# A change to a kernel

A Trainium2 kernel in raw Bass. Each change is traced through the code before it is run; then its result is given, and at the end why.

## The inputs

From the reference program:

~~~python
D_MODEL = 1024
BATCH = 1
SEQ = 256
DEPTH = 2
N_MEM = 256
HEAD_DIM = 64
MIX_WIDTH = 3 * D_MODEL // 4
MIX_HEADS = MIX_WIDTH // HEAD_DIM
MEM_HEADS = 4
MEM_WIDTH = MEM_HEADS * HEAD_DIM
NSA_KV_GROUPS = 4
NSA_GROUP_SIZE = MIX_HEADS // NSA_KV_GROUPS
KV_WIDTH = NSA_KV_GROUPS * HEAD_DIM
CMP_BLOCK = 32
CMP_STRIDE = 16
CMP_HIDDEN = 2 * HEAD_DIM
SEL_BLOCK = 64
SEL_TOPN = 16
WINDOW = 512
NSA_Q_BLOCK = 64
FORCE_SCORE = 1.0e4
NSA_IN = MIX_WIDTH + 6 * KV_WIDTH + 3 * MIX_HEADS + MEM_WIDTH
DECAY_LORA = 64
ICLR_LORA = 64
GATE_LORA = 160
RW_SHIFT = 3 * MIX_WIDTH + DECAY_LORA + ICLR_LORA + GATE_LORA
RW_IN = RW_SHIFT + MEM_WIDTH
GN_EPS = 64e-5
FFN_HIDDEN = -(-8 * D_MODEL // (3 * 256)) * 256
N_NSA = (DEPTH + 1) // 2
N_RWKV = DEPTH // 2
RMS_EPS = 1e-6
NEG_INF = -1e30
DEPTH_2 = 1
CHUNK = 128
N_SGU_GROUPS = 8
SGU_WIDTH = D_MODEL
SGU_GROUP_DIM = SGU_WIDTH // N_SGU_GROUPS
N_HEADS = 8
HEAD_DIM_2 = 128
ATTN_WIDTH = N_HEADS * HEAD_DIM_2
Q_BLOCK = 128
def setup_inputs(seed=0):
    out = dict(first_inputs(seed))
    for name, value in second_inputs(seed + 1).items():
        if name != "x":
            out[name + "_2"] = value
    return out
def setup_inputs(seed=0):
    import zlib
    import numpy as np
    out = dict(_drawn_inputs(seed))
    spreads = {}
    factors = {'norm_mem': 7.099,
     'rw_w2': 50.981,
     'rw_k_k': 24.576,
     'rw_lnx_b': 14.573,
     'nsa_gate_b': 3.416,
     'rw_a2': 3.084,
     'rw_k_a': 6.412,
     'rw_lnx_w': 7.101}
    for name, (base, spread) in spreads.items():
        noise = np.random.default_rng([zlib.crc32(name.encode()), seed]).standard_normal(out[name].shape)
        drawn = base * np.exp(spread * noise) if base else spread * noise
        out[name] = __import__('jax').numpy.asarray(drawn.astype(out[name].dtype))
    for name, factor in factors.items():
        out[name] = (out[name] * factor).astype(out[name].dtype)
    return out
~~~

## The kernel

This version passes the check below. Parts that the changes do not touch are left out, as marked.

~~~python
import math
from contextlib import ExitStack
import numpy as np
import concourse.bass as bass
from concourse import mybir
F32 = mybir.dt.float32
F32R = mybir.dt.float32r
ALU = mybir.AluOpType
ACT = mybir.ActivationFunctionType
AX = mybir.AxisListType
P = 128
D = 1024
S = 256
QT = S // P
# ... lines 15 to 49 left out
def shape_constants():
# ... lines 51 to 53 left out
    parts["ident"] = (i == t)
# ... lines 55 to 65 left out
    for qt in range(QT):
# ... lines 67 to 75 left out
    for qt in range(QT):
# ... lines 77 to 102 left out
def build(nc, T, out, ctx):
    def sb(name, n):
        return ctx.enter_context(nc.sbuf_tensor(name, [P, n], F32))
    sems = {}
    def sem(name):
        if name not in sems:
            sems[name] = ctx.enter_context(nc.semaphore(name))
        return sems[name]
    CAT, cst_np = shape_constants()
    base = (nc.sbuf_base + 63) // 64 * 64
    fixed_at = [0]
    def place(name, n, at=None, dtype=F32):
# ... lines 115 to 119 left out
        assert base + 4 * (column + n) <= nc.sbuf_usable_end
        return nc.alloc_sbuf_tensor_at(name, [P, n], dtype, offset=base + 4 * column)[:, :]
# ... lines 122 to 133 left out
    kmem1 = place("kmem1", 2 * S)
# ... lines 135 to 157 left out
    def tiles(a):
        return a.rearrange("p (k t) -> p k t", t=S)
    HOMES = {"nsa": 48, "wo0": 0, "f0": 48, "z": 48, "wo1": 0, "f1": 48, "b2": 16, "wo2": 0, "f2": 48}
    def home(name):
        return tuple(tiles(act_pair[:, i * KT * S + HOMES[name]:(i + 1) * KT * S + HOMES[name]]) for i in range(2))
    fm_of = {name: home(name) for name in HOMES}
    hT = (tiles(hT_hi), tiles(hT_lo))
# ... lines 165 to 167 left out
    ident = C("ident")
# ... lines 169 to 171 left out
        o, _ = VEC[name]
# ... lines 173 to 230 left out
    mem_fm = tuple(tiles(place(f"mem_{part}", KT * S, MEM + m * KT * S, F32R)) for m, part in enumerate(("hi", "lo")))
# ... lines 232 to 291 left out
    q2, k2 = tiles(take(KT * S)), tiles(take(KT * S))
# ... lines 293 to 306 left out
    bank = [ctx.enter_context(nc.psum_tensor(f"bank{i}", [P, 512], F32)) for i in range(8)]
    number, uses, slots = {}, {}, []
    turn_of, fills, lower = [0, 0], [0] * 8, [3]
    def unit(name, banks=1, slot=None, upper=False, at=None):
        number[name] = len(number)
        uses[name] = []
        for n in range(banks):
            if at is not None:
                uses[name].append((at + n, fills[at + n]))
                fills[at + n] += 1
                continue
            b = 4 + turn_of[1] % 4 if upper else turn_of[0] % lower[0]
            turn_of[upper] += 1
            uses[name].append((b, fills[b]))
            fills[b] += 1
        if slot:
            slots.append((name, slot))
# ... lines 324 to 337 left out
        def loads(dst):
            d = dst.rearrange("p (k n) -> p k n", k=KT)
            for p in range(2):
                h, after = head_of(p, 2 * j), head_of(p, 2 * j + 1)
                if after == h + 1:
                    yield (d[:, :, p * P:(p + 1) * P], cols(w, h * DH, (h + 2) * DH))
                    continue
                for a, one in enumerate((h, after)):
                    yield (d[:, :, p * P + a * DH:p * P + (a + 1) * DH], cols(w, one * DH, (one + 1) * DH))
        return loads
    def ffn_units(tag, wa, a0, wb, b0, wo):
        for j in range(FT):
            unit(f"{tag}_in{j}", 1, slot_pair(wa, a0 + j * P, wb, b0 + j * P))
            if j == 0:
                unit(f"scale_{tag}", upper=True)
        for j in range(FT // 2):
            unit(f"{tag}_out{j}", 4 if j == 0 else 0, slot_rows(wo, j), upper=True)
        align()
    nsa = T["nsa_w_in"][0]
    MW = H * DH
    GL = MW + 6 * 256
    proj = {name: slot_cols(nsa, MW + j * 256, MW + (j + 1) * 256)
            for j, name in enumerate(("kc", "vc", "ks", "vs", "kw", "vw"))}
    proj |= {f"q{j}": slot_q(nsa, j) for j in range(3)}
    proj |= {"gl": slot_cols(nsa, GL, GL + 3 * H), "qm0": slot_cols(nsa, GL + 3 * H, GL + 3 * H + 256)}
    mem_w = {f"{n}mem{l}": slot_cols(T["w_mem_kv"][l], o, o + 256) for l in range(2) for n, o in (("k", 0), ("v", 256))}
    proj |= mem_w
    for name in ("q0", "q1", "ks", "vs", "gl", "kc", "glT", "vc", "q2", "kw", "hid0", "vw", "hid1",
                 "qm0", "kcb", "vcb", "kmem0", "cs0", "cs1", "vmem0"):
# ... lines 367 to 375 stand in the diff
    MEM_UNITS = ("kmem0", "vmem0", "kmem1", "vmem1")
    lower[0], turn_of[0] = 4, 0
    for j in range(4):
        unit(f"wo0_{j}", 4 if j == 0 else 0, slot_rows(T["w_o"][0], j))
    ffn_units("f0", T["w_ffn_in"][0], 0, T["w_ffn_in"][0], FFN, T["w_ffn_out"][0])
    rw = T["rw_w_in"][0]
    Z_ORDER = (9, 10, "qm1", 3, 4, 5, 0, 1, 2, 6, 7, 8)
    for j in Z_ORDER:
        if j == "qm1":
            unit("qm1", 1, slot_cols(rw, 2592, 2848))
        else:
            unit(f"z{j}", 1, slot_cols(rw, j * 256, j * 256 + (256 if j < 10 else P)))
        if j == 9:
            unit("scale_z", upper=True)
        if j == 3:
            for i in range(3):
                unit(f"w2_{i}"), unit(f"a2_{i}")
        if j == 5:
            for i in range(3):
                unit(f"g2_{i}")
        if j == 0:
            unit("kn")
        if j in (2, 7):
            for i in range(3):
                unit(f"kb_{i}" if j == 2 else f"bs_{i}")
    EARLY_Z, LATE_Z = 5, ["z0", "z1", "z2", "z6", "z7", "z8"]
    PR = range(2)
    SCORE_BLOCKS = [(j, p) for j in range(3) for p in range(2)]
    turn_t, turn_e = [0], [0]
# ... lines 405 to 408 left out
    def merge_unit(kind, pr, s, gi):
        if kind == "e":
            unit(f"e{pr}_{s}_{gi}", at=4 + turn_e[0] % 2 if pr else (4, 5, 3)[gi])
            turn_e[0] += 1
        else:
            unit(f"t{pr}_{s}_{gi}", at=turn_t[0] % 2 if pr else gi)
            turn_t[0] += 1
    def first_units(pr):
        for p in range(2):
            unit(f"y0{pr}_{p}", at=6 + p)
    def z_units(c):
        unit(f"z{c}c", 2, at=6)
    def u_units(c):
        unit(f"u{c}c_0", at=6), unit(f"u{c}c_1", at=7)
    def late_units(c):
        if c < 3:
            unit(f"h{c}c", at=2)
        unit(f"o{c}c", at=3)
# ... lines 427 to 435 left out
    def row_units(pr, parts):
        for w in parts:
            for h in range(2):
                unit(f"tr{pr}_{w}_{h}", 1, at=ROW_BANKS[pr, w][h])
    def score_units(pr, js):
        for j in js:
            for p in range(2):
                unit(f"sc{pr}_{j}_{p}", 1, at=SCORE_BANKS[pr, j][p])
    row_units(0, (0, 1))
    score_units(0, range(3))
    unit("crT", at=2)
# ... lines 447 to 460 left out
    def out_row(j):
        unit(f"wo1_{j}", 4 if j == 3 else 0, slot_rows(T["w_o"][1], j), at=4)
    for j in range(3):
        unit(f"gm_{j}")
    unit("gv")
    out_row(3)
    for j in range(3):
        unit(f"gr_{j}")
# ... lines 469 to 474 left out
    def block2_unit(name):
        a = SOURCE[name[:2]] + int(name[2]) * 256
        unit(name, 1, slot_cols(w2in, a, a + 256))
    for j in range(4):
        block2_unit(f"sv{j}")
        if j == 1:
            unit("scale_b", upper=True)
    unit("wsT0"), unit("wsT1")
    unit("sf", 1, slot_cols(w2in, 7168, 7176))
    for name in ("fq", "fk", "fv"):
        for j in range(4):
            block2_unit(f"{name}{j}")
            if name == "fq" and j == 0:
                unit("sfT")
            if name == "fk" and j == 1:
                unit("cc")
    FOX_FILL = ["su0", "su1", "su2", "su3", "ga0", "ga1", "ga2", "ga3", "gb0", "gb1"]
    for n, name in enumerate(FOX_FILL):
        block2_unit(name)
        if n in (4, 5):
            unit(f"sgu{2 * n - 8}"), unit(f"sgu{2 * n - 7}")
    block2_unit("gb2"), block2_unit("gb3")
    align()
    for j in range(4):
        unit(f"wo2_{j}", 4 if j == 0 else 0, slot_rows(T["w_out_2"][0], j))
# ... lines 500 to 521 left out
    def parts_of(name, raw, tiles):
        if name not in ("q0", "q1", "q2"):
            return [(raw, tiles)]
        heads = raw.rearrange("p (k s a d) -> p k a s d", s=2, a=2, d=DH)
        tiled = [t.rearrange("p (k a s d) -> p k a s d", s=2, a=2, d=DH) for t in tiles]
# ... lines 527 to 530 left out
    def bank_of(name, i=0):
        return bank[uses[name][i][0]]
    def filled(name):
        return unit_done, number[name] + 1
    def evacuated(name, i=0):
        b, before = uses[name][i]
        return bank_free[b], before + 1
    def counter(name):
        return {"step": name, "counts": {}, "last": None}
    def tick(own, name=None):
        name = name or own["step"]
        own["counts"][name] = own["counts"].get(name, 0) + 1
# ... lines 543 to 545 left out
        b, before = uses[name][i]
# ... lines 547 to 554 left out
    def head_parts(n):
        kind, i = heads[n]
        if kind == "mem1":
            k = kmem1[:, :].rearrange("p (g t) -> p g t", g=2)
# ... lines 559 to 581 left out
    score_bank = lambda n: bank[4 + n % 2]
    pt_bank = bank[6]
    o_bank = lambda n: bank[7]
    pair_o_bank = bank[3][:, 0:4 * DH].rearrange("p (h q d) -> p h q d", h=2, q=QT)
# ... lines 586 to 599 left out
    def _(sp):
# ... lines 601 to 628 left out
        for i in range(4):
            sp.wait_ge(sem("post_added"), 5 + i)
# ... lines 631 to 633 left out
        sp.wait_ge(sem("y_out"), 64)
    @block.gpsimd
    def _(pool):
        own = counter("pool_step")
        pool.memset(bn[:, 0:1], 1.0).then_inc(tick(own), 1)
        pool.memset(vec_rows, 0.0).then_inc(tick(own, "vec_zero"), 1)
        pool.memset(s_cmp.rearrange("p q r a n -> p (q r a n)"), 0.0).then_inc(tick(own, "pad_zero"), 1)
        for v in range(2):
            pool.wait_ge(*evacuated(("kc", "vc")[v]))
            for b in range(2):
                for p in range(2):
                    pool.dma_start(doubled[b * DH:(b + 1) * DH, v, :, p, :],
                                   kcvT[p * DH:(p + 1) * DH, v, :, :]).then_inc(sem(f"doubled_in{v}"), 16)
        pool.wait_ge(sem("csum_ready"), 1)
        pool.tensor_tensor(sg, csum, sg, ALU.subtract).then_inc(tick(own, "cexc_ready"), 1)
        for pr in PR:
            pool.wait_ge(*evacuated(f"sc{pr}_2_1"))
            for li, s in enumerate(MERGES):
                for gi in range(3):
                    n = len(MERGES) * pr + li
                    if n >= 2:
                        pool.wait_ge(*filled(f"e{(n - 2) // len(MERGES)}_{MERGES[(n - 2) % len(MERGES)]}_{gi}"))
                    pool.tensor_tensor(
                        cms[n % 2][gi], sc(pr, slice(gi * 4, gi * 4 + 4))[:, :, 0, :],
                        C(f"merge{s}").unsqueeze(1).to_broadcast((P, 4, CH)), ALU.mult).then_inc(tick(own, "merge_part"), 1)
    @block.tensor
    def _(pe):
        def begin(name):
# ... lines 662 to 667 stand in the diff
        def piece(name, i):
            pe.wait_ge(sem("lo_ready"), PIECES * split_no[name] + i + 1)
        def product(o, ahl, bhl, first, final):
            pe.matmul(o, ahl[0], bhl[0], start=first, stop=False)
            pe.matmul(o, ahl[0], bhl[1], start=False, stop=False)
            return pe.matmul(o, ahl[1], bhl[0], start=False, stop=final)
        LEAD = 32
        def lead_product(o, o_long, ahl, bhl, b_long):
            pe.matmul(o_long, ahl[0], b_long, start=True, stop=False)
            pe.matmul(o, ahl[0], bhl[1], start=False, stop=False)
            return pe.matmul(o, ahl[1], bhl[0], start=False, stop=False)
        def lead_unit(name, act):
            begin(name)
            w = split(name, KT)
            long = S + LEAD
            for c in range(2):
                o = bank_of(name)[:, c * S:(c + 1) * S]
                for k in range(KT):
                    if c == 0:
                        tile_ready(k)
                        if k % (KT // PIECES) == 0:
                            piece(name, k // (KT // PIECES))
                    held, moving = [a[:, k, c * P:(c + 1) * P] for a in w], [a[:, k, :] for a in act]
                    if c == 0 and k == 0:
                        lead_product(o, bank_of(name)[:, 0:long], held, moving, act[0].rearrange("p k n -> p (k n)")[:, 0:long])
                    else:
                        ins = product(o, held, moving, k == 0, k == KT - 1)
            ins.then_inc(unit_done, 1)
        def fm_unit(name, act, half=None):
            if half != 1:
                begin(name)
# ... lines 699 to 712 left out
        def tm_unit(name, act, half=None):
            if half != 1:
                begin(name)
# ... lines 716 to 730 left out
        def turn_narrow(name, n):
            begin(f"{name}T")
            pe.wait_ge(*evacuated(name))
            for qt in range(QT):
                ins = pe.transpose(bank_of(f"{name}T")[:, qt * 256:qt * 256 + n], narrow[0:n, qt * P:(qt + 1) * P],
                                   ident[0:n, 0:n])
            ins.then_inc(unit_done, 1)
        def row_unit(tag, j, n, act, rows_made=None, first=0):
# ... lines 739 to 742 left out
            begin(name)
# ... lines 744 to 768 left out
                k = 2 * j + a
                return product(bank_of(f"{tag}0", 2 * qt + half)[:, :], [v[:, k, qt * P:(qt + 1) * P] for v in act],
                               [v[:, a, half * 512:(half + 1) * 512] for v in w[j]], k == 0, k == 2 * n - 1)
            for j in pair:
                if rows_made is not None:
                    pe.wait_ge(sem("hidden_lo"), rows_made + 2 * j + 2)
                tile_ready(2 * j)
                piece(f"{tag}{j}", 1)
                for a in range(2):
                    for half in range(2):
                        ins = last_product(j, a, 0, half)
            ins.then_inc(sem("tile0_done"), 1)
            for half in range(2):
                for j in pair:
                    for a in range(2):
                        ins = last_product(j, a, 1, half)
                    if half:
                        ins.then_inc(unit_done, 1)
                if half == 0:
                    ins.then_inc(sem("half_done"), 1)
        fm_event = [0]
        def to_fm(ready, value, step=0):
            e = fm_event[0]
            fm_event[0] += 1
            for j in range(4):
                pe.wait_ge(sem(ready), value + j * step)
                for a in range(2):
                    for qt in range(QT):
                        k = 2 * j + a
# ... lines 798 to 806 stand in the diff
                        ins = pe.transpose(bank[base + k // 2][:, (k % 2) * S + qt * P:(k % 2) * S + (qt + 1) * P],
# ... lines 808 to 813 stand in the diff
            begin(name)
            pe.wait_ge(sem("diagonal_ready"), SCALES.index(tag) + 1)
            for qt in range(QT):
                ins = pe.matmul(bank_of(name)[:, qt * P:(qt + 1) * P], C("ones"), diagonal[:, qt, :], start=True, stop=True)
            ins.then_inc(unit_done, 1)
        expected = [None]
        def fm_ready():
            expected[0] = 4 * (fm_event[0] - 1)
        def tile_ready(k):
            if expected[0] is not None and k % 2 == 0:
                pe.wait_ge(sem("fm_lo"), expected[0] + k // 2 + 1)
                if k == KT - 2:
                    expected[0] = None
        def all_ready():
            for k in range(0, KT, 2):
                tile_ready(k)
        def scores(n):
            q, k, _, _, segs = head_parts(n)
            kind, i = heads[n]
            if n >= 2 and n - 2 in stage:
                pe.wait_ge(sem("exp_done" if heads[n - 2][0].startswith("mem") else "nmax_ready"), n - 1)
            for qt, c, nk in segs:
                ins = pe.matmul(score_bank(n)[:, c:c + nk], q[:, qt * P:(qt + 1) * P], k[:, 0:nk],
                                start=True, stop=(kind != "fox"))
                if kind == "fox":
                    ins = pe.matmul(score_bank(n)[:, c:c + nk], sel[:, i, :], ccum[:, 0:nk],
                                    start=False, stop=True)
            ins.then_inc(sem("scores_full"), 1)
        def turn(n):
# ... lines 843 to 845 left out
            for qt, kt, c in blocks_of(n):
                ins = pe.transpose(pt_bank[:, c:c + P], sbuf_p[:, (n % 2) * 512 + c:(n % 2) * 512 + c + P], ident)
# ... lines 848 to 852 left out
                pe.wait_ge(sem("o_read"), n)
# ... lines 854 to 899 left out
        def wkv():
            half = [slice(q * CH, (q + 1) * CH) for q in range(2)]
            def cross_turn():
                begin("crT")
                pe.wait_ge(sem("o_read"), MH)
                for a in range(2):
                    for qt in range(QT):
                        ins = pe.transpose(bank_of("crT")[:, a * S + qt * P:a * S + (qt + 1) * P],
                                           cross[:, qt, a * P:(a + 1) * P], ident)
                ins.then_inc(unit_done, 1)
            def token_rows(pr, parts):
                tok = slice(pr * P, (pr + 1) * P)
                for w in parts:
# ... lines 913 to 915 left out
                    for h in range(2):
                        name = f"tr{pr}_{w}_{h}"
                        begin(name)
                        for a in range(3):
                            ins = pe.transpose(bank_of(name)[:, a * P:(a + 1) * P], src[:, 3 * h + a, tok], ident)
                        ins.then_inc(unit_done, 1)
            def chunk_scores(pr, js):
                for j in js:
                    begin(f"sc{pr}_{j}_0"), begin(f"sc{pr}_{j}_1")
# ... lines 925 to 935 left out
            def first_sums(pr):
                for p in range(2):
                    begin(f"y0{pr}_{p}")
# ... lines 939 to 945 left out
            def merge_left(pr, li, gi):
                name = f"e{pr}_{MERGES[li]}_{gi}"
                begin(name)
# ... lines 949 to 955 left out
            def merge_right(pr, li, gi):
                name = f"t{pr}_{MERGES[li]}_{gi}"
                begin(name)
# ... lines 959 to 964 left out
            def state_sums(c):
                begin(f"z{c}c")
# ... lines 967 to 976 left out
            def chunk_rows(c):
# ... lines 978 to 981 left out
                for p in range(2):
                    begin(f"u{c}c_{p}")
# ... lines 984 to 989 left out
                if c < 3:
                    begin(f"h{c}c")
                begin(f"o{c}c")
# ... lines 993 to 1003 left out
                            hc = slice((2 * i + p) * DH, (2 * i + p + 1) * DH)
                            pe.matmul(bank_of(f"h{c}c")[half[p], i * DH:(i + 1) * DH], kbv_tm[pr][rq, 1, hc],
                                      kbv_tm[pr][rq, 2, hc], start=(i == 0), stop=False)
                if c:
                    pe.wait_ge(sem("out_part"), 2 * c)
                    for i in range(NT):
                        for p in range(2):
                            ins = pe.matmul(bank_of(f"o{c}c")[half[p], i * DH:(i + 1) * DH], state[half[p], c % 2, i, :],
                                            ar[half[p], 1, i, c * CH:(c + 1) * CH], start=False, stop=False)
                    ins.then_inc(sem("out_part"), 1)
            def chunk_out(c):
                pr, rq = c // 2, half[c % 2]
                for p in range(2):
                    pe.wait_ge(*evacuated(f"u{c}c_{p}"))
                for i in range(NT):
                    for p in range(2):
                        u = p * NT + i
                        if c < 3:
                            ins = pe.matmul(bank_of(f"h{c}c")[half[p], i * DH:(i + 1) * DH],
                                            kbv_tm[pr][rq, 0, (2 * i + p) * DH:(2 * i + p + 1) * DH],
                                            u_tm[rq, u * DH:(u + 1) * DH], start=False, stop=(i == NT - 1))
                if c < 3:
                    ins.then_inc(unit_done, 1)
                if c:
                    pe.wait_ge(sem("out_part"), 2 * c + 1)
                for i in range(NT):
                    for p in range(2):
                        u = p * NT + i
                        ins = pe.matmul(bank_of(f"o{c}c")[half[p], i * DH:(i + 1) * DH], u_tm[rq, u * DH:(u + 1) * DH],
# ... lines 1033 to 1038 stand in the diff
            cross_turn()
            token_rows(0, (2,))
            chunk_scores(1, (0,))
            token_rows(1, range(3))
            chunk_scores(1, (1, 2))
            for pr in PR:
                first_sums(pr)
                for li, s in enumerate(MERGES):
                    for kind, gi in merge_order(pr, s):
                        (merge_left if kind == "e" else merge_right)(pr, li, gi)
                        if pr and gi == 2 and (kind, s) in CHAIN_SLOTS:
                            hop, c = CHAIN_SLOTS[kind, s]
                            hops[hop](c)
            cross_product(0)
            for hop, c in LAST_HOPS:
                hops[hop](c)
                if (hop, c) in CROSS_AFTER:
                    cross_product(CROSS_AFTER[hop, c])
        pe.wait_ge(sem("ident_in"), 16)
        for _ in range(20):
            pe.matmul(bank[2][:, 0:P], ident, ident, start=True, stop=True)
        pe.wait_ge(sem("vec_in"), VEC_DMAS * 16)
        pe.transpose(bank[0][:, 0:P], vec_rows, ident).then_inc(sem("table_full"), 1)
        to_fm("tm_ready", 1)
        fm_ready()
        def hidden_layer(v):
            name = f"hid{v}"
            begin(name)
            pe.wait_ge(sem(f"cmp_in{v}"), 16)
# ... lines 1068 to 1073 left out
        def compressed_rows():
            pe.wait_ge(sem("small_in"), 16 * SMALL_DMAS)
            begin("kcb")
            pe.wait_ge(*evacuated("hid0"))
            for p in range(2):
                ins = pe.matmul(bank_of("kcb")[p * DH:(p + 1) * DH, 0:2 * NCMP], cmp_w2[:, 0:DH],
                                hid[:, 0, p * 30:(p + 1) * 30], start=True, stop=True)
            ins.then_inc(unit_done, 1)
            begin("vcb")
            pe.wait_ge(*evacuated("hid1"))
            for g in range(G):
                o = (g % 2) * 30 + (g // 2) * NCMP
                a = 2 * (g % 2) + g // 2
                ins = pe.matmul(bank_of("vcb")[32 * a:32 * a + NCMP, 0:DH], hid[:, 1, o:o + NCMP],
                                cmp_w2[:, DH:2 * DH], start=True, stop=True)
            ins.then_inc(unit_done, 1)
        def compressed_scores():
            pe.wait_ge(*evacuated("kcb"))
            begin("cs0"), begin("cs1")
            for qt in range(QT):
                for i in range(NT):
                    c = (qt * NT + i) * 16
                    for p in range(2):
                        r = slice(p * DH, (p + 1) * DH)
                        ins = pe.matmul(bank_of(f"cs{p}")[:, c:c + NCMP], qT[r, i, qt * P:(qt + 1) * P],
                                        kcb[r, (i // R) * NCMP:(i // R + 1) * NCMP], start=True, stop=True)
                        if qt == QT - 1 and i == NT - 1:
                            ins.then_inc(unit_done, 1)
        def compressed_turns():
            pe.wait_ge(sem("pcmp_ready"), 1)
            for qt in range(QT):
                begin(f"pct{qt}")
                for r in range(R):
# ... lines 1107 to 1115 stand in the diff
                    if p:
                        pe.wait_ge(sem("lower_groups"), 2 * qt + 2)
                    for r in range(R):
                        for gp in range(2):
                            rows = slice(32 * (2 * p + gp), 32 * (2 * p + gp) + NCMP)
                            c = (p * R + r) * DH
                            ins = pe.matmul(bank_of(f"oc{2 * qt + gp}")[:, c:c + DH], p_cmpT[rows, qt, r * P:(r + 1) * P],
                                            vcb[rows, :], start=True, stop=True)
                            if r == R - 1:
                                ins.then_inc(unit_done if p else sem("lower_groups"), 1)
        def pair_scores(s):
            needs = {0: ("q0", "ks"), 2: ("q1",), 4: ("q2",), 6: ("kw",), 12: ("qm0", "kmem0")}
            for name in needs.get(s, ()):
                pe.wait_ge(*evacuated(name))
            if s:
                pe.wait_ge(sem("pair_exp" if PAIRS[s - 1][0] == "mem0" else "pair_nmax"), s)
            for qt, c, nk in pair_segments(s):
                for p in range(2):
                    q, k, _ = pair_operands(s, p)
                    ins = pe.matmul(bank[4 + p][:, c:c + nk], q[:, qt * P:(qt + 1) * P], k[:, 0:nk], start=True, stop=True)
            ins.then_inc(sem("pair_scored"), 1)
        def pair_turn(s):
            pe.wait_ge(sem("pair_exp"), s + 1)
            for p in range(2):
                for qt, kt, c in pair_blocks(s):
                    ins = pe.transpose(bank[6 + p][:, c:c + P], sbuf_p[:, p * 512 + c:p * 512 + c + P], ident)
                ins.then_inc(sem("pair_pt"), 1)
        def pair_values(s):
            needs = {0: ("vs",), 6: ("vw",), 12: ("vmem0",)}
            for name in needs.get(s, ()):
                pe.wait_ge(*evacuated(name))
            if s:
                pe.wait_ge(sem("pair_read"), s)
            for p in range(2):
                pe.wait_ge(sem("pair_copied"), 2 * s + p + 1)
                _, _, v = pair_operands(s, p)
                for qt in range(QT):
                    mine = [(kt, c) for q, kt, c in pair_blocks(s) if q == qt]
                    for m, (kt, c) in enumerate(mine):
                        ins = pe.matmul(pair_o_bank[:, p, qt, :], sbuf_pt[:, p * 512 + c:p * 512 + c + P],
                                        v[:, kt, :], start=(m == 0), stop=(m == len(mine) - 1))
            ins.then_inc(sem("pair_o"), 1)
        def fill(s, half):
            name = FILL[s]
            act = mem_fm if name in MEM_UNITS else fm_of["nsa"]
            (tm_unit if name in ("vw", "vmem0", "vmem1") else fm_unit)(name, act, half)
        def small_units(s):
            if s == 0:
                turn_narrow("gl", 3 * H)
            if s in (3, 4):
                hidden_layer(s - 3)
            if s == 5:
                compressed_rows()
            if s == 6:
                compressed_scores()
# ... lines 1171 to 1177 stand in the diff
            for s in range(len(PAIRS) + 1):
                if s < len(PAIRS):
                    pair_scores(s)
                if s:
                    pair_turn(s - 1)
                if s < 7 or s in (7, 9, 11):
# ... lines 1184 to 1189 stand in the diff
        fm_unit("q0", fm_of["nsa"])
        pe.wait_ge(sem("pos_in"), 64)
        pe.transpose(bank[3][:, 0:80], pos_rows[0:80, :], ident[0:80, 0:80]).then_inc(sem("table_full"), 1)
        fm_unit("q1", fm_of["nsa"])
        to_fm("tm_ready", 2)
        fm_unit("ks", fm_of["nsa"]), tm_unit("vs", fm_of["nsa"]), fm_unit("gl", fm_of["nsa"])
        sparse_attention()
        to_fm("pair_read", len(PAIRS))
        fm_ready()
        for j in range(4):
            row_unit("wo0_", j, 4, fm_of["wo0"])
        residual_to_fm(4, lambda i: evacuated("wo0_0", i))
        ffn("f0")
        residual_to_fm(0, lambda i: evacuated("f0_out0", i))
        def head_sums(name, src, ready, step):
            begin(name)
            for i in range(NT):
                pe.wait_ge(sem(ready), 1 + step * (i // 2))
                ins = pe.matmul(bank_of(name)[0:H, 0:S], C("head_sel")[:, i * H:(i + 1) * H], src[:, i, :],
                                start=(i == 0), stop=(i == NT - 1))
            ins.then_inc(unit_done, 1)
        def head_spread(tag, src):
            for j in range(3):
                begin(f"{tag}_{j}")
                for a in range(2):
                    i = 2 * j + a
                    ins = pe.matmul(bank_of(f"{tag}_{j}")[:, a * S:(a + 1) * S],
                                    head_back[0:H, i * P:(i + 1) * P], src[0:H, :], start=True, stop=True)
                ins.then_inc(unit_done, 1)
        def decay_and_rate():
            pe.wait_ge(sem("lora_in"), 80)
            pe.wait_ge(sem("lora_ready"), 3)
            for j in range(3):
                for n, r in (("w2", slice(0, DH)), ("a2", slice(DH, P))):
                    begin(f"{n}_{j}")
# ... lines 1225 to 1229 left out
        def out_gate():
            for j in range(3):
                begin(f"g2_{j}")
# ... lines 1233 to 1240 left out
        def bonus_sums():
            pe.wait_ge(sem("sumsrc_ready2"), 1)
            for j in range(3):
                begin(f"bs_{j}")
                pe.matmul(bank_of(f"bs_{j}")[:, :], C("head_ones"),
                          bonus[:, 2 * j:2 * j + 2, :].rearrange("p a t -> p (a t)"), start=True, stop=True).then_inc(unit_done, 1)
        def z_with_memory(step):
            fm_unit(LATE_Z[step], fm_of["z"])
            if step == 0:
                head_sums("kn", kk_sq, "sumsrc_ready", 0)
            if step == 2:
                pe.wait_ge(sem("knorm_ready"), 1)
                head_spread("kb", knorm)
            if step == 4:
                bonus_sums()
        fm_unit("z9", fm_of["z"])
        spread_scale("z")
        fm_unit("z10", fm_of["z"])
        fm_unit("qm1", fm_of["z"])
        fm_unit("z3", fm_of["z"])
        decay_and_rate()
        fm_unit("z4", fm_of["z"])
        fm_unit("z5", fm_of["z"])
        out_gate()
        pe.wait_ge(*evacuated("qm1"))
        attention("mem1", z_with_memory)
        wkv()
        pe.wait_ge(*evacuated("o3c"))
        for j in range(3):
            begin(f"gm_{j}")
            pe.matmul(bank_of(f"gm_{j}")[:, :], C("head_ones"),
# ... lines 1272 to 1279 stand in the diff
            pe.wait_ge(sem("mix1_lo"), j + 1)
            row_unit("wo1_", j, 4, fm_of["wo1"], None, 3)
        residual_to_fm(0, lambda i: evacuated("wo1_3", i))
        ffn("f1")
        residual_to_fm(0, lambda i: evacuated("f1_out0", i))
        for j in range(4):
            tm_unit(f"sv{j}", fm_of["b2"])
            if j == 1:
                spread_scale("b")
        for j in range(2):
            begin(f"wsT{j}")
            pe.wait_ge(sem("ws_in"), 16)
            for a in range(4):
                ins = pe.transpose(bank_of(f"wsT{j}")[:, a * P:(a + 1) * P], ws_raw[:, 4 * j + a, :], ident)
            ins.then_inc(unit_done, 1)
        fm_unit("sf", fm_of["b2"])
        def forget_sums():
            begin("cc")
            pe.wait_ge(sem("logf_ready"), 1)
            o = bank_of("cc")
            pe.matmul(o[0:NFH, 0:P], logf[:, 0, :], C("tri"), start=True, stop=True)
            pe.matmul(o[0:NFH, P:S], logf[:, 0, :], C("ones"), start=True, stop=False)
            pe.matmul(o[0:NFH, P:S], logf[:, 1, :], C("tri"), start=False, stop=True).then_inc(unit_done, 1)
        for name in ("fq", "fk"):
            for j in range(4):
                fm_unit(f"{name}{j}", fm_of["b2"])
                if name == "fq" and j == 0:
                    turn_narrow("sf", NFH)
# ... lines 1308 to 1310 left out
            tm_unit(f"fv{j}", fm_of["b2"])
        def spatial_products(js):
            pe.wait_ge(sem("vn_ready"), 1)
            for j in js:
                pe.wait_ge(*evacuated(f"wsT{j % 2}"))
                begin(f"sgu{j}")
                qt, half = j // 2, j % 2
                for a in range(4):
                    g = 4 * half + a
                    ins = pe.matmul(bank_of(f"sgu{j}")[:, a * P:(a + 1) * P], wsT[:, g, :],
                                    v_n[:, qt, g * P:(g + 1) * P], start=True, stop=True)
                ins.then_inc(unit_done, 1)
        pe.wait_ge(*evacuated("cc"))
        for j in range(4):
            for name in ("fq", "fk"):
                pe.wait_ge(*evacuated(f"{name}{j}"))
        stage = STAGES["fox"]
        for m, name in enumerate(FOX_FILL):
            n = stage[0] + m
            if n in stage:
                scores(n)
            tm_unit(name, fm_of["b2"])
            if m in (4, 5):
                spatial_products((2 * m - 8, 2 * m - 7))
            if n - 1 in stage:
                turn(n - 1)
            if n - 2 == stage[0]:
                for j in range(4):
                    pe.wait_ge(*evacuated(f"fv{j}"))
# ... lines 1340 to 1351 stand in the diff
        own = counter("act_step")
        tiles2 = lambda a: a.rearrange("p i t -> p (i t)")
        copy = ACT.Identity
        o, n = CAT["ident"]
        act.dma_start(cst[:, o:o + n], cst_d[:, o:o + n]).then_inc(sem("ident_in"), 16)
        act.wait_ge(sem("vec_zero"), 1)
        for dst, src in vec_loads[0::2]:
            act.dma_start(dst, src).then_inc(sem("vec_in"), 16)
        def squares(r, src):
            if last(own):
                act.wait_ge(*last(own))
            act.activation(sbuf_p, src[:, 0, :], ACT.Square, accum_out=ssq[:, r, 0:1]).then_inc(tick(own, "sq_act"), 1)
        roots = [0]
        def root(r):
            roots[0] += 1
            act.wait_ge(sem("ms_ready"), roots[0])
            act.activation(rms[:, r, :], ssq[:, r, :], ACT.Sqrt).then_inc(tick(own, "rt_ready"), 1)
        act.activation(sbuf_p[:, 0:1], bn[:, 0:1], ACT.Sqrt).then_inc(tick(own), 1)
        act.wait_ge(sem("x_in"), 16)
        squares(0, x_tm)
        root(0)
        for p in range(2):
            act.dma_start(pos_rows[0:2 * CMP_BLOCK, p * DH:(p + 1) * DH],
                          T["nsa_cmp_pos"][0].rearrange("v l d -> (v l) d")).then_inc(sem("pos_in"), 16)
        act.dma_start(pos_rows[64:72, :], T["b_spatial_2"][0]).then_inc(sem("pos_in"), 16)
        act.dma_start(pos_rows[72:80, :], T["final_norm"].rearrange("(k c) -> k c", c=P)).then_inc(sem("pos_in"), 16)
        smalls = [
            (cmp_w2[:, 0:DH], T["nsa_cmp_w2"][0, 0]), (cmp_w2[:, DH:2 * DH], T["nsa_cmp_w2"][0, 1]),
            (gate_b, T["nsa_gate_b"].to_broadcast((P, 3 * H))),
# ... lines 1381 to 1386 left out
        def from_banks(outs, base=4):
            e = fm_event[0]
            fm_event[0] += 1
            for j in range(4):
                act.wait_ge(sem("fm_full"), 4 * e + j + 1)
                for k in (2 * j, 2 * j + 1):
                    for dst, gain in outs:
                        b = bank[base + j][:, (k % 2) * S:(k % 2 + 1) * S]
# ... lines 1395 to 1402 left out
        def split_to(end):
            while split_at[0] < end:
# ... lines 1405 to 1419 left out
                for lo, hi in pieces(new):
                    for raw, tiles in parts_of(new, ring[:, r * SLOT + lo:r * SLOT + hi],
                                               [w_hi[:, (m % SPLITS) * SLOT + lo:(m % SPLITS) * SLOT + hi]]):
                        ins = act.activation(tiles[0], raw, copy)
# ... lines 1424 to 1477 left out
        def post_squares(n, tag, final, after=None):
# ... lines 1479 to 1499 left out
        def ffn(tag, base):
# ... lines 1501 to 1511 left out
        def pair_exps(s):
# ... lines 1513 to 1516 left out
            for p in range(2):
                src = bank[4 + p] if kind == "mem0" else sbuf_s[:, p * 512:(p + 1) * 512]
# ... lines 1519 to 1524 left out
        def pair_copy(s):
# ... lines 1526 to 1528 left out
            for p in range(2):
                act.wait_ge(sem("pair_pt"), 2 * s + p + 1)
                act.activation(sbuf_pt[:, p * 512:p * 512 + w], bank[6 + p][:, 0:w], copy).then_inc(tick(own, "pair_copied"), 1)
# ... lines 1532 to 1542 left out
        def step_end(s):
# ... lines 1544 to 1564 left out
            if s == 10:
                evac("kmem1", kmem1)
# ... lines 1567 to 1702 left out
        act.wait_ge(*evacuated("gv"))
# ... lines 1704 to 1765 left out
        ahead("wo2_0"), ahead("wo2_1")
        post_squares(0, "wo2_0", "wo2_3", "f2_in0")
        act.wait_ge(sem("post_added"), 2)
# ... lines 1769 to 1776 left out
    def _(dve):
# ... lines 1778 to 1800 left out
        def scale_diagonal(scale):
# ... lines 1802 to 1804 left out
            for qt in range(QT):
                ins = dve.tensor_scalar(diagonal[:, qt, :], ident, scale[:, qt:qt + 1], None, ALU.mult)
# ... lines 1807 to 1812 left out
        def post_norm(n, tag, final, gain, base, dst, after=None):
            r = 7 + 2 * n
            for qt in range(QT):
# ... lines 1816 to 1834 left out
                for half in range(2):
                    c = slice(half * 512, (half + 1) * 512)
                    dve.scalar_tensor_tensor(out=dst[:, qt, c], in0=u_g[:, qt, c], scalar=rms[:, r, qt:qt + 1], in1=base[:, qt, c],
                                             op0=ALU.mult, op1=ALU.add).then_inc(tick(own, "post_added"), 1)
# ... lines 1839 to 1842 left out
        def from_banks(outs, base=4):
            e = fm_event[0]
            fm_event[0] += 1
            for j in range(4):
                dve.wait_ge(sem("fm_hi"), 4 * e + j + 1)
                for k in (2 * j, 2 * j + 1):
                    for dst, gain in outs:
                        b = bank[base + j][:, (k % 2) * S:(k % 2 + 1) * S]
# ... lines 1851 to 1860 left out
        def low_piece(m, i):
# ... lines 1862 to 1866 left out
            for raw, tiles in parts_of(name, ring[:, r * SLOT + lo:r * SLOT + hi], [w_hi[:, c].bitcast(F32), w_lo[:, c]]):
                ins = dve.tensor_tensor(tiles[1], raw, tiles[0], ALU.subtract)
# ... lines 1869 to 1953 left out
        def low_hidden(j, base):
            dve.wait_ge(sem("hidden_hi"), base + j + 1)
            dve.tensor_tensor(hT[1][:, j, :], hidden[:, j % 2, :], hT[0][:, j, :].bitcast(F32),
                              ALU.subtract).then_inc(tick(own, "hidden_lo"), 1)
        def ffn(tag, base):
            for j in range(FT):
# ... lines 1960 to 1965 left out
                dve.wait_ge(sem("silu_ready"), base + j + 1)
# ... lines 1967 to 1969 left out
                if j:
                    low_hidden(j - 1, base)
            low_hidden(FT - 1, base)
# ... lines 1973 to 1977 left out
        dve.tensor_copy(vec[:, :], bank[0][:, 0:P]).then_inc(tick(own, "tables"), 1)
# ... lines 1979 to 1995 left out
        def pair_maxima(s):
            kind, i = PAIRS[s]
            dve.wait_ge(sem("pair_scored"), s + 1)
            if kind == "mem0":
                for p in range(2):
                    ins = dve.tensor_reduce(pair_max[:, s, p, :], bank[4 + p][:, :].rearrange("p (q k) -> p q k", q=2),
# ... lines 2002 to 2006 left out
            for p in range(2):
                for qt, c, nk in pair_segments(s):
                    o = p * 512 + c
                    dve.tensor_tensor_reduce(
                        out=sbuf_s[:, o:o + nk], in0=bank[4 + p][:, c:c + nk], in1=C("dist")[:, c:c + nk], scale=1.0,
# ... lines 2012 to 2076 left out
        def compressed_finish():
            part = zshift[:, 0:2 * 384].rearrange("p (b h r d) -> p b h r d", b=2, h=2, r=R)
            for j in range(4):
                qt, gp = divmod(j, 2)
                dve.wait_ge(*filled(f"oc{j}"))
                dve.tensor_tensor(part[:, j % 2],
                                  bank_of(f"oc{j}")[:, 0:384].rearrange("p (h r d) -> p h r d", h=2, r=R),
                                  cc4[:, :, qt, gp].unsqueeze(3).to_broadcast((P, 2, R, DH)),
                                  ALU.mult).then_inc(freed(own, f"oc{j}"), 1)
# ... lines 2086 to 2116 left out
        dve.tensor_copy(posT, bank[3][:, 0:64]).then_inc(tick(own), 1)
        dve.tensor_copy(vecs2, bank[3][:, 64:80]).then_inc(tick(own, "tables"), 1)
# ... lines 2119 to 2333 left out
        dve.wait_ge(*filled("gv"))
        dve.tensor_scalar(narrow[0:H, :], bank_of("gv")[0:H, 0:S], 1.0 / DH, GN_EPS,
                          ALU.mult, ALU.add).then_inc(freed(own, "gv"), 1)
# ... lines 2337 to 2375 left out
        for qt in range(QT):
# ... lines 2377 to 2438 left out
        dve.tensor_copy(sel, ident[:, 0:NFH].unsqueeze(2).to_broadcast((P, NFH, P))).then_inc(tick(own), 1)
# ... lines 2440 to 2495 left out
        ahead("wo2_0"), ahead("wo2_1")
        post_norm(0, "wo2_0", "wo2_3", "mix_post_g_2", x_tm, x_tm, "f2_in0")
# ... lines 2498 to 2528 left out
~~~

## The check

Each version is built for the chip and then run in the instruction-level simulator with its race detector on. The run must end, and the outputs must be finite and agree with the reference within bounds. A version can fail by a data race, a semaphore race, a deadlock, NaN or inf, wrong values, a read of memory that it has not written, or a refusal by the build. The simulator fills memory that was never written with NaN and refuses most reads of bytes that still belong to an earlier tile.

## Change 1, to the kernel above

~~~diff
--- before.py
+++ after.py
@@ -367,9 +367,8 @@
         unit(name, 1, proj.get(name))
     for qt in range(QT):
         unit(f"pct{qt}")
-    unit("kmem1", 1, proj["kmem1"])
-    for j in range(4):
-        unit(f"oc{j}")
+    for name in ("oc0", "oc1", "kmem1", "oc2", "oc3"):
+        unit(name, 1, proj.get(name))
     unit("vmem1", 1, proj["vmem1"])
     FILL = ["kc", "vc", "q2", "kw", "vw", "qm0", "kmem0", "vmem0", "vmem0", "kmem1", "kmem1", "vmem1", "vmem1"]
     DONE_BEFORE = ["gl", "kc", "vc", "q2", "kw", "vw", "qm0", "kmem0", None, "vmem0", None, "kmem1", None, "vmem1"]
@@ -662,6 +661,9 @@
             for b, before in uses.get(name, ()):
                 if before:
                     pe.wait_ge(bank_free[b], before)
+        def idle_products(o, n):
+            for _ in range(n):
+                pe.matmul(o[:, 0:P], ident, ident, start=True, stop=True)
         def split(name, k):
             b, n = split_no[name] % SPLITS, width[name]
             return [w[:, b * SLOT:b * SLOT + n].rearrange("p (k n) -> p k n", k=k) for w in (w_hi, w_lo)]
@@ -798,9 +800,12 @@
                         src = tm[:, qt, k * P:(k + 1) * P]
                         ins = pe.transpose(bank[4 + j][:, a * S + qt * P:a * S + (qt + 1) * P], src, ident)
                 ins.then_inc(sem("fm_full"), 1)
-        def residual_to_fm(base, ready):
+        def residual_to_fm(base, ready, meanwhile=None):
             fm_event[0] += 1
             for qt in range(QT):
+                if meanwhile and qt:
+                    begin(meanwhile)
+                    idle_products(bank_of(meanwhile), 14)
                 for half in range(2):
                     pe.wait_ge(*ready(2 * qt + half))
                     for k in range(4 * half, 4 * half + 4):
@@ -808,6 +813,8 @@
                                            x_tm[:, qt, k * P:(k + 1) * P], ident)
                         if qt and k % 2:
                             ins.then_inc(sem("fm_full"), 1)
+            if meanwhile:
+                idle_products(bank_of(meanwhile), 7)
             fm_ready()
         def spread_scale(tag):
             name = f"scale_{tag}"
@@ -1033,6 +1040,8 @@
                                         sc(pr, u)[rq, 0, 1, :], start=False, stop=(i == NT - 1))
                 ins.then_inc(unit_done, 1)
             hops = {"z": state_sums, "u": chunk_rows, "late": chunk_out}
+            begin("tr0_0_0")
+            idle_products(bank_of("tr0_0_0"), 16)
             pe.wait_ge(sem("wkv_ready"), 1)
             token_rows(0, (0, 1))
             chunk_scores(0, range(3))
@@ -1107,9 +1116,9 @@
                     ins = pe.transpose(bank_of(f"pct{qt}")[:, r * P:(r + 1) * P],
                                        s_cmp[:, qt, r].rearrange("p a n -> p (a n)"), ident)
                 ins.then_inc(unit_done, 1)
-        def compressed_values():
+        def compressed_values(tiles):
             pe.wait_ge(*evacuated("vcb"))
-            for qt in range(QT):
+            for qt in tiles:
                 begin(f"oc{2 * qt}"), begin(f"oc{2 * qt + 1}")
                 pe.wait_ge(*evacuated(f"pct{qt}"))
                 for p in range(2):
@@ -1171,7 +1180,7 @@
             if s == 8:
                 compressed_turns()
             if s == 10:
-                compressed_values()
+                compressed_values((1,))
         def sparse_attention():
             pe.wait_ge(sem("fm_lo"), 8)
             pe.wait_ge(sem("tables"), 2)
@@ -1184,6 +1193,8 @@
                     fill(s, 0)
                 if s:
                     pair_values(s - 1)
+                if s == 10:
+                    compressed_values((0,))
                 if s < 7 or s in (8, 10, 12):
                     fill(s, 1)
                 small_units(s)
@@ -1272,8 +1283,12 @@
                       y_fm[:, 2 * j:2 * j + 2, :].rearrange("p a t -> p (a t)"), start=True, stop=True).then_inc(unit_done, 1)
         for step in (4, 5, 6):
             cross_product(step)
+        begin("gv")
+        idle_products(bank_of("gv"), 14)
         head_sums("gv", zt, "squares_ready", 1)
         cross_product(7)
+        begin("gr_0")
+        idle_products(bank_of("gr_0"), 7)
         pe.wait_ge(sem("rstd_ready"), 1)
         head_spread("gr", narrow)
         for j in range(3):
@@ -1340,12 +1355,16 @@
             if n - 2 in stage:
                 values(n - 2)
         tm_unit("gb2", fm_of["b2"]), tm_unit("gb3", fm_of["b2"])
+        pe.wait_ge(*evacuated("gb0"))
+        idle_products(bank_of("gb0"), 8)
         to_fm("tm_ready", 3, 1)
+        begin("wo2_0")
+        idle_products(bank_of("wo2_0"), 7)
         fm_ready()
         for j in range(2):
             row_unit("wo2_", j, 4, fm_of["wo2"])
         last_rows("wo2_", 4, fm_of["wo2"])
-        residual_to_fm(4, lambda i: (sem("post_added"), i + 1))
+        residual_to_fm(4, lambda i: (sem("post_added"), i + 1), "f2_in0")
         ffn("f2")
     @block.scalar
     def _(act):
~~~

### Trace

1. The diff, in order.
 - Unit list: `kmem1, oc0..oc3` becomes `oc0, oc1, kmem1, oc2, oc3`. This alters unit numbers, PSUM banks and fill counts, followed by `vmem1`.
 - New `idle_products(o, n)`: n matmuls of `ident` by `ident` into columns 0:128 of a bank.
 - `residual_to_fm` gains `meanwhile`: a `begin` and 14 products before tile 1, then 7 after the transposes.
 - `wkv`: `begin("tr0_0_0")` and 16 products before the `wkv_ready` wait.
 - `compressed_values(tiles)`: tile 0 now runs at s = 10 before `fill(10, 1)`, tile 1 in `small_units(10)`.
 - 14 products in `gv`, 7 in `gr_0`.
 - 8 products in `gb0`'s bank after its evacuation, 7 in `wo2_0`.
 - The last residual names `f2_in0`.

2. Legality of `idle_products`. Both operands are `ident`, [128,128] F32 in SBUF, loaded before `pe.wait_ge(sem("ident_in"), 16)`. The output is 128 fp32 columns of one bank, the same form as the existing warm-up `pe.matmul(bank[2][:, 0:P], ident, ident, ...)`. It increments nothing, so `unit_done` is untouched and `filled(name)` keeps its meaning.

3. Does `unit_done` still match `number`? `FILL[9]` and `FILL[10]` are both `kmem1`: half 0 at s = 9, half 1 at s = 10. At s = 10 PE issues `pair_scores(10)`, `pair_turn(9)`, `pair_values(9)`, tile 0 (oc0 and oc1 increment at p = 1), `fill(10,1)` (kmem1's completion), then tile 1 (oc2, oc3). At s = 11 vmem1 starts. Completion order oc0, oc1, kmem1, oc2, oc3, vmem1 equals the new numbering. The Trainium skill's TensorE page states that matmuls complete in program order, so the counts hold.

4. Banks with `lower` = 3. Let vmem0 have bank v. Then pct0 = v+1, pct1 = v+2, oc0 = v, oc1 = v+1, kmem1 = v+2, oc2 = v, oc3 = v+1, vmem1 = v+2 (mod 3). Before the change, kmem1 = v, oc0 = v+1, oc1 = v+2, oc2 = v, oc3 = v+1, vmem1 = v+2. Between its halves kmem1 holds v+2, while oc0 and oc1 write v and v+1. No opening matmul of oc clears kmem1's partial state. `pair_o_bank` is bank 3 and scores use 4 and 5, all disjoint.

5. Does an earlier start create a cycle? kmem1's begin at s = 9 now waits for pct1's evacuation, where it waited for vmem0's. pct1 is turned in `small_units(8)`. At s = 9 `pair_scores(9)` and `pair_turn(8)` have been issued, but `pair_values(8)` comes after the blocked fill. The evacuator of pct1 is in left-out lines. A cycle would need that evacuation to sit behind a read of pair 8's result, and nothing printed shows that. The question stays a residual risk.

6. oc0 in v waits for vmem0's evacuation, which the former code already required at s = 9 for kmem1. oc1 in v+1 waits for pct0, whose evacuation the old tile 0 also awaited in step 10 after `pair_values(9)`. Both are met no later than before.

7. oc2 waits for oc0's evacuation and oc3 for oc1's, with PE stopped at the end of s = 10. Formerly oc3 waited for oc0 at that same place, so DVE was already reaching `compressed_finish` with PE stopped there. Its loop frees j = 0 after `filled("oc0")`, then j = 1 after `filled("oc1")`; both are filled before PE blocks. The left-out tail of each trip could matter, but the printed `part[:, j % 2]` gives each of j = 0 and 1 its own half. vmem1 in v+2 waits for kmem1, which ACT evacuates at `if s == 10`. No cycle appears there.

8. `lower_groups`: tile 0 waits for 2 and tile 1 for 4. Each tile's p = 0 trips give two increments, so the values are 2 and 4. Splitting the call changes no total.

9. `wkv`'s early products. `begin("tr0_0_0")` waits for `bank_free` at the bank's prior fill, and the unit is the first of `row_units(0, (0, 1))`, so no later unit is overtaken. Could the bank be one of the uncounted attention banks 4 to 7? `ROW_BANKS` is left out. Before its last value products PE needs the exponentials read out of 4 and 5 and the turned copy out of 6, leaving bank 7's `o_read` as the only uncounted reader, and that wait belongs to `cross_turn`. A tr0_0_0 bank among 0 to 3 is counted through the z units. Real transposes then overwrite the products.

10. `gv` and `gr_0`. `begin("gv")` is followed by `head_sums`, which begins the same unit and opens with `start=(i == 0)`; DVE reads only [0:H, 0:S] after `filled("gv")`. With units gm_0..2, gv and four banks, gr_0 reuses gm_0's bank. gm_0's result must leave before variances exist, so its evacuation does not await gr_0. `wo1` accumulates from bank 4 upwards, so `cross_product(7)` shares no bank with these. `head_spread` reopens with `start=True` over both halves.

11. gb0. After gb0 come gb1, gb2, gb3 in rotation of four, so gb0's bank is next filled by `wo2`. The explicit wait `evacuated("gb0")` puts the reader behind. Banks 4 to 7, written by `to_fm`, are different. `begin("wo2_0")` waits for the four gb evacuations; those values feed the sum that raises `tm_ready`, awaited in `to_fm` just before. `row_unit` then writes with `k == 0` as start.

12. `f2_in0`. After wo2_0 takes four lower banks, f2_in0 returns to the bank of index 0, that is tile 0, half 0. The begin stands in trip qt = 1, after `post_added` 1 and 2, which follow the reading of that tile. `last_rows` completed tile 0's writes under `tile0_done`. Tile 1's readers use other banks. Transposes go to 4 to 7. `fm_unit` then opens with `start=True` over 256 columns, and c = 128 opens its own columns, so the 128 idle columns never survive. Could `post_norm(..., "f2_in0")` withhold the free until f2_in0 is filled? That would already have stopped the former code, whose f2_in0 also needs the bank and `post_added`.

13. Weighing. No printed line gives a race or a stale sum: each idle product is behind a `begin` or an evacuation wait, and each is overwritten by a start. The riskiest new access is kmem1's start at s = 9 in pct1's bank, ordered by `begin`'s `bank_free` wait; a deadlock through left-out evacuation order, or an uncounted bank for tr0_0_0, is the remaining doubt. The forecast is a pass.

Verdict before the run: it passes the check (chance of passing: 80 in 100).

### Result

The version passed the check. It also gave the right result on a Trainium2 chip.

## Why change 1 passed

A near version failed with a data race:

~~~text
PsumBankConflict: PSUM bank conflict (core 0): PE WRITE(bank7) and the earlier DVE READ(bank7) both use PSUM bank 7, partitions 0-31, and nothing orders them: the earlier instruction is DVE instruction #1093 and engine PE is only synchronized with DVE instructions through #1090.
[cut]
~~~

From that version to this one:

~~~diff
--- before.py
+++ after.py
@@ -1356,5 +1356,6 @@
                 values(n - 2)
         tm_unit("gb2", fm_of["b2"]), tm_unit("gb3", fm_of["b2"])
-        idle_products(bank[7], 8)
+        pe.wait_ge(*evacuated("gb0"))
+        idle_products(bank_of("gb0"), 8)
         to_fm("tm_ready", 3, 1)
         begin("wo2_0")
~~~

The place most easily broken is the filler put before `to_fm("tm_ready", 3, 1)`, while DVE may still be reading the results of the last attention heads.

The near version wrote that filler to `bank[7]`, which is also `o_bank`. Its message says that nothing orders PE's write after DVE read #1093 of bank 7, because PE was synchronized only through #1090. That read is likely the evacuation of the last head's output; its line is not printed. `idle_products` itself contains no wait. Before the filler existed, the next write to bank 7 printed after the loop was the transpose for `j = 3` in `to_fm`, behind `pe.wait_ge(sem(ready), value + j * step)`, that is `tm_ready` at 6.

This version names gb0's bank and first runs `pe.wait_ge(*evacuated("gb0"))`. Units `gb0` to `gb3` rotate over banks 0 to 3, so none of the other three falls in gb0's bank, and the next unit there belongs to `wo2_0`, whose `begin` follows. The awaited count therefore covers the bank's last reader, and bank 7 is left alone.

The rule is the PSUM page's and the message's: PE may not write a bank and quadrant that DVE is reading, so a wait must order them. No chip run of the near version is shown.

The trace in hindsight. The forecast was right. Step 11 decided it: it saw that "gb0's bank is next filled by `wo2`", that the wait puts the reader behind, and that `to_fm` uses banks 4 to 7. The bank rotation, the unit order and the `lower_groups` totals all recount as written.

Step 13 ranked another access as riskiest; the near run shows a failure one bank choice away, at step 11's place. Steps 5, 7 and 9 rested on left-out evacuation lines and on `ROW_BANKS`. Step 11's remark on what raises `tm_ready` was also unprinted, but was not needed beside the `begin`. The pass settles for the simulator that no deadlock or unordered access followed from these; the separate chip run also gave the right result.

To carry over. When filler matmuls are added to keep PE busy, check for the chosen PSUM bank that a wait before the first filler covers that bank's last reader, especially for a bank such as `o_bank` whose reads are not counted through `bank_free`.
